# A change to a kernel

A Trainium2 kernel in raw Bass for eight cores. Each change is traced through the code before it is run; then its result is given, and at the end why.

## The inputs

From the reference program:

~~~python
D_MODEL = 1024
BATCH = 1
SEQ = 1024
DEPTH = 1
SSM_EXPAND = 2
SSM_D_INNER = SSM_EXPAND * D_MODEL
SSM_HEAD_DIM = 64
SSM_HEADS = SSM_D_INNER // SSM_HEAD_DIM
SSM_GROUPS = 8
SSM_STATE = 128
SSM_CONV = 4
SSM_CHUNK = 256
SSM_XBC = SSM_D_INNER + 2 * SSM_GROUPS * SSM_STATE
SC_WIDTH = D_MODEL
SC_CONV = 3
D_IN_PROJ = SSM_D_INNER + SSM_XBC + SSM_HEADS + 4 * SC_WIDTH
SPLIT_Z = SSM_D_INNER
SPLIT_XBC = SPLIT_Z + SSM_XBC
SPLIT_DT = SPLIT_XBC + SSM_HEADS
SPLIT_SCB = SPLIT_DT + SC_WIDTH
SPLIT_SCC = SPLIT_SCB + SC_WIDTH
SPLIT_SCX = SPLIT_SCC + SC_WIDTH
N_BRANCH = 2
DN_ALPHA = (2 * DEPTH) ** 0.25
DN_BETA = (8 * DEPTH) ** -0.25
LN_EPS = 1e-5
RMS_EPS = 1e-5
DT_MIN = 1e-3
DT_MAX = 1e-1
kernel_name = "hybrid_ssd_shortconv_gated_merge"
_drawn_inputs = setup_inputs
def setup_inputs(seed: int = 0) -> dict:
    key = jax.random.key(seed)
    ks = jax.random.split(key, 20)
    f32 = jnp.float32
    nrm = lambda k, shape, sc: jax.random.normal(k, shape, f32) * sc
    u_dt = jax.random.uniform(ks[7], (DEPTH, SSM_HEADS), f32)
    dt0 = jnp.exp(u_dt * (math.log(DT_MAX) - math.log(DT_MIN)) + math.log(DT_MIN))
    dt_bias = dt0 + jnp.log(-jnp.expm1(-dt0))
    return {
        "x": nrm(ks[0], (BATCH, SEQ, D_MODEL), 1.0),
        "c": nrm(ks[1], (BATCH, D_MODEL), 1.0),
        "w_mod": nrm(ks[2], (DEPTH, D_MODEL, 3 * D_MODEL), 0.5 * D_MODEL ** -0.5),
        "b_mod": nrm(ks[3], (DEPTH, 3 * D_MODEL), 0.01),
        "w_in": nrm(ks[4], (DEPTH, D_MODEL, D_IN_PROJ), D_MODEL ** -0.5),
        "conv_ssm_w": nrm(ks[5], (DEPTH, SSM_CONV, SSM_XBC), SSM_CONV ** -0.5),
        "conv_ssm_b": nrm(ks[6], (DEPTH, SSM_XBC), 0.01),
        "dt_bias": dt_bias,
        "a_log": jnp.log(jax.random.uniform(ks[8], (DEPTH, SSM_HEADS), f32, 1.0, 16.0)),
        "d_skip": 1.0 + nrm(ks[9], (DEPTH, SSM_HEADS), 0.1),
        "ssm_norm_w": 1.0 + nrm(ks[10], (DEPTH, SSM_D_INNER), 0.1),
        "conv_sc_w": nrm(ks[11], (DEPTH, SC_CONV, SC_WIDTH), SC_CONV ** -0.5),
        "w_branch_a": nrm(ks[12], (DEPTH, SSM_D_INNER, D_MODEL), DN_BETA * SSM_D_INNER ** -0.5),
        "w_branch_b": nrm(ks[13], (DEPTH, SC_WIDTH, D_MODEL), DN_BETA * SC_WIDTH ** -0.5),
        "w_gate": nrm(ks[14], (DEPTH, D_MODEL, N_BRANCH * D_MODEL), D_MODEL ** -0.5),
        "b_gate": nrm(ks[15], (DEPTH, N_BRANCH * D_MODEL), 0.01),
        "w_out": nrm(ks[16], (DEPTH, D_MODEL, D_MODEL), DN_BETA * D_MODEL ** -0.5),
        "ln_g": 1.0 + nrm(ks[17], (DEPTH, D_MODEL), 0.1),
        "ln_b": nrm(ks[18], (DEPTH, D_MODEL), 0.01),
    }
def setup_inputs(seed=0):
    import zlib
    import numpy as np
    out = dict(_drawn_inputs(seed))
    spreads = {}
    factors = {'b_mod': 8.0,
     'conv_ssm_b': 8.0,
     'd_skip': 8.0,
     'ssm_norm_w': 6.386,
     'b_gate': 30.065,
     'ln_b': 5.848}
    for name, (base, spread) in spreads.items():
        noise = np.random.default_rng([zlib.crc32(name.encode()), seed]).standard_normal(out[name].shape)
        drawn = base * np.exp(spread * noise) if base else spread * noise
        out[name] = __import__('jax').numpy.asarray(drawn.astype(out[name].dtype))
    for name, factor in factors.items():
        out[name] = (out[name] * factor).astype(out[name].dtype)
    return out
~~~

## The kernel

This version passes the check below. Parts that the changes do not touch are left out, as marked.

~~~python
import numpy as np
import concourse.bass as bass
from concourse import mybir
F32 = mybir.dt.float32
F32R = mybir.dt.float32r
ALU = mybir.AluOpType
ACT = mybir.ActivationFunctionType
N_CORES = 8
P = 128
SEQ = 1024
D = 1024
KT = D // P
CH = SEQ // P
OWN = SEQ - P
HALF = 512
INNER = 2 * D
GROUPS = 8
GW = INNER // GROUPS
HEADS = 32
HPG = HEADS // GROUPS
HD = INNER // HEADS
HALO = 4
WIN = P + HALO
LN_EPS = 1e-5
RMS_EPS = 1e-5
ALPHA = 2.0 ** 0.25
X_COL = INNER
B_COL = X_COL + INNER
C_COL = B_COL + GROUPS * P
DT_COL = C_COL + GROUPS * P
SCB_COL = DT_COL + HEADS
SCC_COL = SCB_COL + D
SCX_COL = SCC_COL + D
SCG_COL = SCX_COL + D
CONV_W = 0
CONV_B = CONV_W + 4 * 32
SC_W = CONV_B + 32
B_MOD = SC_W + 3 * 8
NORM_W = B_MOD + 16
C_VEC = NORM_W + 16
MASK = C_VEC + 8
N_PAR = MASK + CH
R_DTB, R_ALOG, R_DSKIP, R_GATE = 0, HEADS, 2 * HEADS, 3 * HEADS
R_MOD = R_GATE + 2 * D
R_LNG = R_MOD + D
R_LNB = R_LNG + D
N_ROWS = R_LNB + D
RAW, RING = 3, 5
TAIL_RAW = 4
AHEAD = RING - 1
CV = 2
QUARTERS = 4
QT = KT // QUARTERS
X_BY_SCALAR = 6
MOD_RING = 2
WIN_RING = 3
LO_PARTS = 2
LO_COLS = HALF // LO_PARTS
# ... lines 59 to 86 left out
WINDOWS = ("C", "SCC", "SCX")
N_UNITS = {"first": 2, "P": 1, "Z": 4, "SG": 4, "SB": 4, "GT": 4,
           "WB": 2, "WA": 1, "WO": 2}
WHOLE = ("WB", "WO")
N_TFILLS = {"dt": 2, "dtT": 1, "decay": 1, "T": 2, "A": 1, "state": 1, "y": 1, "yT": 1, "qT": 1, "mT": 1, "gate": 2}
N_OFILLS = {"C": 1, "SCC": 1, "SCX": 1, "Z": 1, "SG": 1, "SB": 1, "GT": 1, "WB": 1, "WA": 1, "WO": 1}
def numbered():
    unit, tfill, ofill = {}, {}, {}
    n = t = o = 0
    for job in schedule():
        unit[job], tfill[job], ofill[job] = n, t, o
        n += N_UNITS.get(job[0], 0)
        t += N_TFILLS.get(job[0], 0)
        if job[0] in ("WB", "WO") and job[1] % 2:
            ofill[job] = ofill[(job[0], job[1] - 1)]
        else:
            o += N_OFILLS.get(job[0], 0)
    return unit, tfill, ofill, n
def tile_kind(i):
    return divmod(i, 3)
def conv_tile(i):
    g, r = tile_kind(i)
    return 16 + g if r == 0 else 2 * g + r - 1
def build(nc, x, par_in, rows_in, w_mod, w_mod_gate, w_dt, w_units, w_windows, out):
# ... lines 111 to 114 left out
    def lo_by_vector(n):
        return n in vector_units
    def slot_before(n):
        return max(m for m in range(n % RING, n, RING) if m not in whole_units)
    def split_count(n):
        return sum(m not in whole_units for m in range(n + 1))
    def lo_value(n):
        return sum(lo_by_vector(m) == lo_by_vector(n) and m not in whole_units for m in range(n + 1))
    top = [1152]
    def place(name, shape, dt=F32, at=None):
        size = (4 * int(np.prod(shape[1:])) + 31) // 32 * 32
        where = top[0] if at is None else at
        if at is None:
            top[0] += size
        return nc.alloc_sbuf_tensor_at(name, shape, dt, offset=where)
    u2 = place("u2", [P, 2, KT, SEQ], F32R)
    u_at = top[0] - 64 * 1024
    w_sc = place("w_sc", [P, 2, QUARTERS, KT // 2, HALF], at=u_at)
    raw = place("raw", [P, RAW, 1024])
    w_hi = place("w_hi", [P, RING, 1024], F32R)
    w_lo = place("w_lo", [P, RING, 1024], F32R)
    w_win = place("w_win", [P, WIN_RING, 1024])
    u_win = place("u_win", [P, KT, WIN])
    cv_at = top[0]
    cv = place("cv", [P, CV, SEQ])
    bt_at = top[0]
    bt = place("bt", [P, CH, P])
    xw_at = top[0]
    xw = place("xw", [P, CH, GW])
    xt_at = top[0]
    xt = place("xt", [P, CH, D])
# ... lines 146 to 149 left out
    acc_g = place("acc_g", [P, D], at=xt_at + 24576)
    v_sc = place("v_sc", [P, KT, P], at=xt_at + 28672)
    h_f = place("h_f", [P, KT, P])
    acc_m = place("acc_m", [P, QUARTERS, HALF], at=cv_at + 4096)
    mod_at = top[0]
    wm = place("wm", [P, MOD_RING, D])
    bg_row = place("bg_row", [P, HALF])
# ... lines 157 to 166 left out
    wdt_raw = place("wdt_raw", [P, KT, HEADS], at=xw_at)
    wdt = place("wdt", [P, KT, 2 * HEADS], F32R, at=xw_at + 1024)
    dt_raw = place("dt_raw", [2 * HEADS, SEQ], at=xw_at + 3072)
    uf = place("uf", [P, 2, HALF], at=cv_at)
    st = place("st", [P, GW])
    dx = place("dx", [P, GW])
    cbm = place("cbm", [P, P])
# ... lines 174 to 177 left out
    ident = place("ident", [P, P])
# ... lines 179 to 181 left out
    ones = place("ones", [P, P])
    par = place("par", [P, N_PAR])
# ... lines 184 to 193 left out
    shift = place("shift", [P, KT])
    scale1 = place("scale1", [P, KT])
    stats = place("stats", [P, 2, 2, 6])
    mv = place("mv", [P, CH, 2])
    rstd = place("rstd", [P, CH])
    shift_x = place("shift_x", [P, CH], at=xw_at + 7424)
# ... lines 200 to 211 left out
    lng_b = place("lng_b", [P, D], at=u_at + 20480)
    lnb_b = place("lnb_b", [P, D], at=u_at + 28672)
    pair = [nc.alloc_psum_tensor(f"pair{k}", [P, SEQ], F32) for k in range(2)]
    tb = [nc.alloc_psum_tensor(f"tb{k}", [P, HALF], F32) for k in range(2)]
    ow = [nc.alloc_psum_tensor(f"ow{k}", [P, HALF], F32) for k in range(2)]
    x_order = [0, 2, 4, 6, 1, 3, 5, *range(7, 2 * KT)]
    u_order = [0, 2, 1, 3, *range(4, 2 * KT)]
    x_ring = [f for f in x_order if f >= 4]
    u_by_vector = (2 * KT - 2, 2 * KT - 1)
    def x_bank(f):
        return (pair[f // 2][:, HALF * (f % 2):HALF * (f % 2 + 1)] if f < 4 else
                (tb[0][:], tb[1][:], ow[0][:])[x_ring.index(f) % 3])
    S = nc.alloc_semaphore
    consts = S("consts")
    par_in_s, heads_in, wdt_in = S("par_in"), S("heads_in"), S("wdt_in")
# ... lines 227 to 230 left out
    uwin_s, uwin_ready = S("u_window_copied"), S("u_window_masked")
# ... lines 232 to 234 left out
    t_filled, t_free = S("t_filled"), [S("t_free0"), S("t_free1")]
    o_free = [S("o_free0"), S("o_free1")]
    ln_s, var_s, root_s, rstd_s = S("ln_steps"), S("variance_and_eps"), S("inverse_root"), S("rstd_ready")
    xn_act, xn_vec = S("x_normed_act"), S("x_normed_vec")
    sc_in = [S(f"w_sc_in{k}") for k in range(2 * QUARTERS)]
    mod_s, mod_sum, mod_ready, gate_s = S("mod_steps"), S("mod_summed"), S("mod_ready"), S("gate_steps")
    x_filled, uf_s, uhi_s, ulo_s, um_s = S("x_filled"), S("u_written"), S("u_hi"), S("u_lo"), S("u_masked")
    ulo_vec, um_vec = S("u_lo_by_vector"), S("u_masked_by_vector")
    tap_s, conv_s, silu_s = S("first_tap"), S("taps_added"), S("tile_ready")
# ... lines 244 to 254 left out
    GT_ORDER = [i for kind, i in jobs if kind == "GT"]
# ... lines 256 to 258 left out
    def raw_slot(n):
        m = n - tail
        if m < 0:
            return n % RAW
        turn = m % (RAW + TAIL_RAW)
        return RAW + turn if turn < TAIL_RAW else (tail - RAW + turn - TAIL_RAW) % RAW
    def raw_loads(n):
        return sum(raw_slot(m) == raw_slot(n) for m in range(n + 1))
    def raw_unit(n):
        slot = raw_slot(n)
        if slot < RAW:
            return raw[:, slot, :].rearrange("p (j c) -> p j c", j=2)
        return raw_tail[:, 2 * (slot - RAW):2 * (slot - RAW) + 2, 0:HALF]
    def hi_unit(n):
        return w_hi[:, n % RING, :].rearrange("p (j c) -> p j c", j=2)
    def lo_unit(n):
        return w_lo[:, n % RING, :].rearrange("p (j c) -> p j c", j=2)
    def last_unit(job):
        return unit[job] + N_UNITS[job[0]] - 1
    def wait_used(eng, job):
        eng.wait_ge(used, last_unit(job) + 1)
    def wait_window(eng, job):
        eng.wait_ge(win_used, win_count(job) + 1)
    def wait_t(eng, t):
        eng.wait_ge(t_filled, t + 1)
    def wait_t_read(eng, t):
        eng.wait_ge(t_free[t % 2], t // 2 + 1)
    def wait_o_read(eng, o):
        eng.wait_ge(o_free[o % 2], o // 2 + 1)
    def wait_lo(eng, n):
        eng.wait_ge(lo_vec if lo_by_vector(n) else lo_pool, lo_value(n))
    def u_lo_value(f):
        upto = u_order[:u_order.index(f) + 1]
        return sum((m in u_by_vector) == (f in u_by_vector) for m in upto)
    def wait_u_lo(eng, f):
        eng.wait_ge(ulo_vec if f in u_by_vector else ulo_s, u_lo_value(f))
    def wait_u(eng, f):
        eng.wait_ge(um_vec if f in u_by_vector else um_s, u_lo_value(f))
    def u_lo(tensor_tensor, eng, p, done, masked):
        f = u_order[p]
        kt, t = divmod(f, 2)
        hs = slice(HALF * t, HALF * (t + 1))
        tensor_tensor(u2[:, 1, kt, hs], uf[:, p % 2, :], u2[:, 0, kt, hs], ALU.subtract).then_inc(done, 1)
        eng.wait_ge(done, u_lo_value(f))
        ends = u2[:, :, kt, hs].rearrange("p a (c n) -> p a c n", c=4)[:, :, :, P - HALO:P]
        mask = par[:, MASK + 4 * t:MASK + 4 * t + 4].unsqueeze(2).unsqueeze(1).broadcast_to([P, 2, 4, HALO])
        tensor_tensor(ends, ends, mask, ALU.mult).then_inc(masked, 1)
    def bg_of(k):
        return bg_last if k == len(GT_ORDER) - 1 else bg_row
    def heads_of(row, g, n=HPG, h0=0):
        return row[:, HPG * g + h0:HPG * g + h0 + n]
    with nc.Block() as block:
        @block.sync
        def _(sp):
            def load_gate_mod(m):
                if m >= MOD_RING:
                    sp.wait_ge(gate_s, m - MOD_RING + 1)
                if m < KT:
                    sp.dma_start(wm[:, m % MOD_RING, :], w_mod_gate[m]).then_inc(mod_in[m % MOD_RING], 16)
                else:
                    sp.dma_start(wm[0:1, m % MOD_RING, :], rows_in[0:1, R_MOD:R_MOD + D]).then_inc(mod_in[m % MOD_RING], 16)
            def load_unit(n):
                if tail <= n < tail + TAIL_RAW:
                    wait_used(sp, ("P", 3 * GROUPS - 1))
                elif n >= RAW:
                    before = n - (RAW + TAIL_RAW if n >= tail else RAW)
                    if before in whole_units:
                        sp.wait_ge(used, before + 1)
                    else:
                        wait_lo(sp, before)
                sp.dma_start(raw_unit(n), w_units[n].rearrange("p (j c) -> p j c", j=2)).then_inc(raw_in[raw_slot(n)], 16)
            def load_x(first, end):
                for c in range(first, end):
                    sp.dma_start(xt[:, c, :], x[P * c:P * (c + 1), :]).then_inc(x_in[c], 16)
            def load_quarter(qd):
                for h in range(2):
                    sp.dma_start(w_sc[:, h, qd, :, :], w_mod[qd, h]).then_inc(sc_in[2 * qd + h], 16)
            sp.dma_start(par[:], par_in).then_inc(par_in_s, 16)
            load_x(0, CH // 2)
            load_quarter(0)
            load_unit(0)
            load_x(4, 5)
            load_unit(1)
            load_x(5, CH)
            for qd in range(1, QUARTERS):
                load_quarter(qd)
            sp.dma_start(wdt_raw[:], w_dt).then_inc(wdt_in, 16)
            sp.dma_start(heads_row[:], rows_in[0:1, 0:R_GATE].partition_broadcast(P).rearrange("p a d -> p (a d)")
                         ).then_inc(heads_in, 16)
            def load_window(job):
                k = win_count(job)
                if k >= WIN_RING:
                    sp.wait_ge(win_used, k - WIN_RING + 1)
                sp.dma_start(w_win[:, k % WIN_RING, :], w_windows[k]).then_inc(win_in[k % WIN_RING], 16)
            gt_loaded = [0]
            def load_gate_bias():
                k = gt_loaded[0]
                gt_loaded[0] += 1
                if k == len(GT_ORDER) - 1:
                    sp.wait_ge(gate_s, KT + 1)
                elif k:
                    wait_o_read(sp, ofill[("GT", GT_ORDER[k - 1])])
                sp.dma_start(bg_of(k)[:],
                             rows_in[0:1, R_GATE + HALF * GT_ORDER[k]:R_GATE + HALF * (GT_ORDER[k] + 1)]
                             .partition_broadcast(P).rearrange("p a d -> p (a d)")).then_inc(bg_in, 16)
# ... lines 364 to 392 left out
        def _(act):
            a_ = nc.scalar
            split = [0]
            def split_hi(upto):
                while split[0] <= min(upto, n_units - 1):
                    n = split[0]
                    split[0] += 1
                    if n in whole_units:
                        continue
                    act.wait_ge(raw_in[raw_slot(n)], 16 * raw_loads(n))
                    if n >= RING:
                        act.wait_ge(used, slot_before(n) + 1)
                    a_.copy(hi_unit(n), raw_unit(n)).then_inc(hi_done, 1)
            def normalise(c):
                act.wait_ge(rstd_s, c // (CH // 2) + 1)
                a_.activation(xt[:, c, :], xt[:, c, :], ACT.Identity, bias=shift_x[:, c:c + 1],
                              scale=rstd[:, c:c + 1]).then_inc(xn_act, 1)
            def u_fill(p):
                f = u_order[p]
                kt, t = divmod(f, 2)
                act.wait_ge(x_filled, x_order.index(f) + 1)
                act.wait_ge(mod_ready, 2 * (kt // QT + 1))
                if p >= 2:
                    wait_u_lo(act, u_order[p - 2])
                    if u_order[p - 2] % 2:
                        act.wait_ge(uwin_s, sum(m % 2 for m in u_order[:p - 1]))
                a_.activation(uf[:, p % 2, :], x_bank(f), ACT.Identity, bias=shift[:, kt:kt + 1],
                              scale=scale1[:, kt:kt + 1]).then_inc(uf_s, 1)
                act.wait_ge(uf_s, p + 1)
                a_.copy(u2[:, 0, kt, HALF * t:HALF * (t + 1)], uf[:, p % 2, :]).then_inc(uhi_s, 1)
                if t:
                    a_.copy(u_win[:, kt, :], uf[:, p % 2, HALF - WIN:HALF]).then_inc(uwin_s, 1)
            for c in range(CH // 2):
                normalise(c)
            split_hi(1)
            for p in range(2):
                u_fill(p)
            for c in range(CH // 2, X_BY_SCALAR):
                normalise(c)
            unit_after = {8: 2, 10: 3, 15: 4}
            for p in range(2, 2 * KT):
                u_fill(p)
                if p in unit_after:
                    split_hi(unit_after[p])
                if p == 13:
                    act.wait_ge(wdt_in, 16)
                    a_.copy(wdt[:, :, 0:HEADS], wdt_raw[:]).then_inc(wdt_hi_s, 1)
            for job in jobs:
                kind, i = job
# ... lines 442 to 446 left out
                elif kind == "dt":
                    act.wait_ge(heads_in, 16)
                    a_.activation(exp_a[:], heads_row[:, R_ALOG:R_ALOG + HEADS], ACT.Exp).then_inc(exp_a_s, 1)
                    for k in range(2):
                        wait_t(act, t + k)
# ... lines 452 to 531 left out
        def _(pool):
# ... lines 533 to 544 left out
            def split_lo(n):
                pool.wait_ge(hi_done, split_count(n))
                for j in range(2):
                    for h in range(LO_PARTS):
                        cs = slice(LO_COLS * h, LO_COLS * (h + 1))
                        last = g_.tensor_tensor(lo_unit(n)[:, j, cs], raw_unit(n)[:, j, cs], hi_unit(n)[:, j, cs],
                                                ALU.subtract)
                last.then_inc(lo_pool, 1)
            roots = [0]
            def inverse_root(out, var, scale, eps, root, done):
                roots[0] += 1
                g_.tensor_scalar(ms[:, 0:root], var, scale, eps, ALU.mult, ALU.add).then_inc(var_s, 1)
                pool.wait_ge(var_s, roots[0])
                g_.tensor_tensor(out, ms[:, 0:root], mhalf[:, 0:root], ALU.pow).then_inc(done, 1)
            def x_rstd(half):
                cs = slice(CH // 2 * half, CH // 2 * (half + 1))
                pool.wait_ge(ln_s, 3 * CH // 2 * (half + 1))
                inverse_root(rstd[:, cs], mv[:, cs, 1], 1.0, LN_EPS, CH // 2, root_s)
            def y_root(g):
                pool.wait_ge(sq_s, g + 1)
                inverse_root(y_rstd[:, g:g + 1], sq[:, g:g + 1], 1.0 / GW, RMS_EPS, 1, y_rstd_s)
            pool.wait_ge(par_in_s, 16)
            x_rstd(0)
            for n in range(2):
                split_lo(n)
            x_rstd(1)
            for p, f in enumerate(u_order):
                if f not in u_by_vector:
                    pool.wait_ge(uhi_s, p + 1)
                    u_lo(g_.tensor_tensor, pool, p, ulo_s, um_s)
                if f == 13:
                    pool.wait_ge(wdt_hi_s, 1)
                    g_.tensor_tensor(wdt[:, :, HEADS:2 * HEADS], wdt_raw[:], wdt[:, :, 0:HEADS], ALU.subtract
                                     ).then_inc(wdt_lo_s, 1)
# ... lines 579 to 582 left out
            for n in range(2, n_units):
# ... lines 584 to 587 left out
                if n in am_at:
                    g = am_at[n]
                    pool.wait_ge(dts, 13)
                    wait_t(pool, tfill[("decay", 0)])
                    if g:
                        wait_t(pool, tfill[("A", g - 1)])
                    for am, a_own in ((am_hi, a_hi), (am_lo, a_lo)):
                        g_.tensor_tensor(am[:], tri[:].unsqueeze(1).broadcast_to([P, HPG, P]),
# ... lines 596 to 600 left out
        def _(dve):
            v = nc.vector
            dve.wait_ge(par_in_s, 16)
            def x_rstd(half):
                cs = slice(CH // 2 * half, CH // 2 * (half + 1))
                dve.wait_ge(root_s, half + 1)
                v.scalar_tensor_tensor(out=shift_x[:, cs], in0=mv[:, cs, 0], scalar=-1.0, in1=rstd[:, cs],
                                       op0=ALU.mult, op1=ALU.mult).then_inc(rstd_s, 1)
            def x_stats(c):
                dve.wait_ge(x_in[c], 16)
                if c >= 2:
                    dve.wait_ge(ln_s, 3 * (c - 1))
                for k in range(2):
                    v.bn_stats(stats[:, c % 2, k, :], xt[:, c, HALF * k:HALF * (k + 1)]).then_inc(ln_s, 1)
                dve.wait_ge(ln_s, 3 * c + 2)
                v.bn_aggr(mv[:, c, :], stats[:, c % 2, :, :].rearrange("p a b -> p (a b)")).then_inc(ln_s, 1)
            def add_mod(qd, k):
                h, j = divmod(k, KT // 2)
                acc, rows, c_k = acc_m[:, qd, :], w_sc[:, h, qd, j, :], par[:, C_VEC + k:C_VEC + k + 1]
                if j == 0:
                    dve.wait_ge(sc_in[2 * qd + h], 16)
                if k == 0:
                    v.tensor_scalar(acc, rows, c_k, None, ALU.mult).then_inc(mod_s, 1)
                else:
                    dve.wait_ge(mod_s, KT * qd + k)
                    v.scalar_tensor_tensor(out=acc, in0=rows, scalar=c_k, in1=acc, op0=ALU.mult, op1=ALU.add
                                           ).then_inc(mod_s, 1)
            def add_gate_mod(m):
                dve.wait_ge(mod_in[m % MOD_RING], 16 * (m // MOD_RING + 1))
                rows = wm[:, m % MOD_RING, :]
                if m:
                    dve.wait_ge(gate_s, m)
                if m == 0:
                    v.tensor_scalar(acc_g[:], rows, par[:, C_VEC:C_VEC + 1], None, ALU.mult).then_inc(gate_s, 1)
                elif m < KT:
                    v.scalar_tensor_tensor(out=acc_g[:], in0=rows, scalar=par[:, C_VEC + m:C_VEC + m + 1], in1=acc_g[:],
                                           op0=ALU.mult, op1=ALU.add).then_inc(gate_s, 1)
                else:
                    v.tensor_tensor(acc_g[0:1, :], acc_g[0:1, :], rows[0:1, :], ALU.add).then_inc(gate_s, 1)
            def split_lo(n):
                dve.wait_ge(hi_done, split_count(n))
                v.tensor_tensor(lo_unit(n), raw_unit(n), hi_unit(n), ALU.subtract).then_inc(lo_vec, 1)
            def mod_columns(qd):
                kts, c0 = slice(QT * qd, QT * (qd + 1)), 2 * QT * qd
                dve.wait_ge(mod_sum, qd + 1)
                v.tensor_tensor(shift[:, kts], ow[1][:, c0:c0 + QT], par[:, B_MOD + c0:B_MOD + c0 + QT], ALU.add
                                ).then_inc(mod_ready, 1)
                v.scalar_tensor_tensor(out=scale1[:, kts], in0=ow[1][:, c0 + QT:c0 + 2 * QT], scalar=1.0,
                                       in1=par[:, B_MOD + c0 + QT:B_MOD + c0 + 2 * QT], op0=ALU.add, op1=ALU.add
                                       ).then_inc(mod_ready, 1)
            for c in range(CH // 2):
                x_stats(c)
            x_rstd(0)
            for k in range(KT):
                add_mod(0, k)
            x_stats(CH // 2)
            mod_columns(0)
            for c in range(CH // 2 + 1, CH):
                x_stats(c)
            x_rstd(1)
            dve.wait_ge(rstd_s, 2)
            for c in range(X_BY_SCALAR, CH):
                v.tensor_scalar(xt[:, c, :], xt[:, c, :], rstd[:, c:c + 1], shift_x[:, c:c + 1], ALU.mult, ALU.add
                                ).then_inc(xn_vec, 1)
            for qd in range(1, QUARTERS):
                for k in range(KT):
                    add_mod(qd, k)
                    if qd > 1 and k == 1:
                        mod_columns(qd - 1)
            mod_columns(QUARTERS - 1)
            for f in u_by_vector:
                p = u_order.index(f)
                dve.wait_ge(uhi_s, p + 1)
                u_lo(v.tensor_tensor, dve, p, ulo_vec, um_vec)
            dve.wait_ge(uwin_s, KT)
            v.tensor_scalar(u_win[:, :, 0:HALO], u_win[:, :, 0:HALO], par[:, MASK + CH - 2:MASK + CH - 1], None, ALU.mult
                            ).then_inc(uwin_ready, 1)
            def dt_steps(t):
                step = [0]
                def done(ins):
                    step[0] += 1
                    ins.then_inc(dts, 1)
# ... lines 683 to 685 left out
                dve.wait_ge(heads_in, 16)
                v.tensor_tensor(dtv[0][:], parts[:, :, 0, :], bias, ALU.add).then_inc(dt_sum_s, 1)
                dve.wait_ge(dt_sum_s, 1)
                v.tensor_tensor(dtv[0][:], parts[:, :, 1, :], dtv[0][:], ALU.add).then_inc(t_free[t % 2], 1)
                wait_t_read(dve, t)
                done(v.scalar_tensor_tensor(out=dtv[1][:], in0=dtv[0][:], scalar=-1.0, in1=dtv[0][:],
# ... lines 692 to 911 left out
        def _(pe):
            mm = nc.tensor.matmul
            tr = nc.tensor.transpose
            def three(bank, s_hi, s_lo, m_hi, m_lo, start, stop):
                mm(bank, s_hi, m_hi, start=start, stop=False)
                mm(bank, s_hi, m_lo, start=False, stop=False)
                return mm(bank, s_lo, m_hi, start=False, stop=stop)
            def tile_part(n, i, h, ks):
                s, hs = n % RING, slice(HALF * h, HALF * (h + 1))
                for k in ks:
                    f = slice(P * k, P * (k + 1))
                    last = three(pair[i % 2][:, hs], w_hi[:, s, f], w_lo[:, s, f], u2[:, 0, k, hs], u2[:, 1, k, hs],
                                 k == 0, k == KT - 1)
                return last
            def unit_block(bank, n, j, hi, lo):
                wait_lo(pe, n)
                for k in (2 * j, 2 * j + 1):
                    s, cs = n % RING, slice(HALF * (k % 2), HALF * (k % 2 + 1))
                    last = three(bank[:], hi[:, k, :], lo[:, k, :], w_hi[:, s, cs], w_lo[:, s, cs], k == 0, k == KT - 1)
                last.then_inc(used, 1)
            def whole_block(bank, n, j, rows):
                pe.wait_ge(raw_in[raw_slot(n)], 16 * raw_loads(n))
                for k in (2 * j, 2 * j + 1):
                    last = mm(bank[:], rows[:, k, :], raw_unit(n)[:, k % 2, :], start=k == 0, stop=k == KT - 1)
                last.then_inc(used, 1)
            def t_bank(t):
                if t >= 2:
                    wait_t_read(pe, t - 2)
                return tb[t % 2]
            def o_bank(o):
                if o >= 2:
                    wait_o_read(pe, o - 2)
                return ow[o % 2]
            def x_transposes(f):
                kt, t = divmod(f, 2)
                pe.wait_ge(xn_act, X_BY_SCALAR if t else CH // 2)
                if t:
                    pe.wait_ge(xn_vec, CH - X_BY_SCALAR)
                if f >= 4 and x_ring.index(f) >= 3:
                    pe.wait_ge(uf_s, u_order.index(x_ring[x_ring.index(f) - 3]) + 1)
                for j in range(4):
                    last = tr(x_bank(f)[:, P * j:P * (j + 1)], xt[:, 4 * t + j, P * kt:P * (kt + 1)], ident[:])
                last.then_inc(x_filled, 1)
            def mod_sums(qd):
                pe.wait_ge(mod_s, KT * (qd + 1))
                if qd:
                    pe.wait_ge(mod_ready, 2 * qd)
                for j in range(2 * QT):
                    last = mm(ow[1][:, 2 * QT * qd + j:2 * QT * qd + j + 1], acc_m[:, qd, P * j:P * (j + 1)], ones[:, 0:1],
                              start=True, stop=True)
                last.then_inc(mod_sum, 1)
            def first_tile(n, f):
                k, h = divmod(f, 2)
                wait_lo(pe, n)
                wait_u(pe, f)
                if k == 0:
                    pe.wait_ge(uf_s, u_order.index(2 * n + h) + 1)
                last = tile_part(n, n, h, (k,))
                if f == 2 * KT - 1:
                    last.then_inc(used, 1)
            pe.wait_ge(consts, 5)
            x_transposes(0)
            mod_sums(0)
            for f in (2, 4, 6):
                x_transposes(f)
            first_tile(0, 0)
            first_tile(1, 0)
            first_tile(0, 2)
            for f in (1, 3):
                x_transposes(f)
            first_tile(1, 2)
            x_transposes(5)
            first_tile(0, 1)
            first_tile(1, 1)
            mod_sums(1)
            first_tile(0, 3)
            first_tile(1, 3)
            for qd in range(1, QUARTERS):
                x_transposes(2 * QT * qd + 3)
                for j in range(2 * QT):
                    f = 2 * QT * qd + j
                    for n in range(2):
                        first_tile(n, f)
                    if qd < QUARTERS - 1:
                        if j == 1:
                            mod_sums(qd + 1)
                        if j < 3:
                            x_transposes(f + 4)
            for job in jobs:
                kind, i = job
                n, t, o = unit[job], tfill[job], ofill[job]
# ... lines 1003 to 1014 left out
                elif kind == "Q":
                    tile_part(unit[("P", i)], i, 1, range(KT)).then_inc(used, 1)
                elif kind == "dtT":
                    bank = t_bank(t)
# ... lines 1019 to 1118 left out
def lay_out_units(w_in, w_gate, w_a, w_b, w_out):
    def stationary(w):
        return [w.reshape(KT, P, P).transpose(1, 0, 2).reshape(P, KT * P)]
    def moving(w):
        return [w[2 * P * j:2 * P * (j + 1)].reshape(2, P, HALF).transpose(1, 0, 2).reshape(P, 2 * HALF)
                for j in range(w.shape[0] // (2 * P))]
    def prefix(i):
        g, r = tile_kind(i)
        c0 = B_COL + P * g if r == 0 else X_COL + GW * g + P * (r - 1)
        return stationary(w_in[:, c0:c0 + P])
    units, windows = [], []
    for kind, i in schedule():
        if kind == "first":
            units += prefix(0) + prefix(1)
        elif kind == "P":
            units += prefix(i)
        elif kind in WINDOWS:
            c0 = {"C": C_COL, "SCC": SCC_COL, "SCX": SCX_COL}[kind] + P * i
            windows += stationary(w_in[:, c0:c0 + P])
        elif kind in ("Z", "SG", "SB"):
            c0 = {"Z": 0, "SG": SCG_COL, "SB": SCB_COL}[kind] + HALF * i
            units += moving(w_in[:, c0:c0 + HALF])
        elif kind == "GT":
            units += moving(w_gate[:, HALF * i:HALF * (i + 1)])
        elif kind == "WB":
            units += moving(w_b[:, HALF * (i // 2):HALF * (i // 2 + 1)])[2 * (i % 2):2 * (i % 2) + 2]
        elif kind == "WA":
            g, b = divmod(i, 2)
            units += moving(w_a[GW * g:GW * (g + 1), HALF * b:HALF * (b + 1)])
        elif kind == "WO":
            units += moving(w_out[:, HALF * (i // 2):HALF * (i // 2 + 1)])[2 * (i % 2):2 * (i % 2) + 2]
    return np.stack(units), np.stack(windows)
def kernel(**inputs):
# ... lines 1152 to 1157 left out
    sc_w = a["conv_sc_w"][0].reshape(3, 8, P).transpose(2, 1, 0).reshape(P, 3 * 8)
    b_mod, w_mod = a["b_mod"][0], a["w_mod"][0]
    b_shift, b_scale = columns(b_mod[0:D]), columns(b_mod[D:2 * D])
    quarter = lambda row, qd: slice(row + QT * P * qd, row + QT * P * (qd + 1))
    w_sc = np.stack([np.concatenate([w_mod[:, quarter(0, qd)], w_mod[:, quarter(D, qd)]], 1)
                     .reshape(2, KT // 2, P, HALF).transpose(0, 2, 1, 3) for qd in range(QUARTERS)])
    b_sc = [b[:, QT * qd:QT * (qd + 1)] for qd in range(QUARTERS) for b in (b_shift, b_scale)]
    rows = np.concatenate([a["dt_bias"][0], a["a_log"][0], a["d_skip"][0], a["b_gate"][0], b_mod[2 * D:],
                           a["ln_g"][0], a["ln_b"][0]])[None]
    w_in = a["w_in"][0]
    w_dt = w_in[:, DT_COL:DT_COL + HEADS].reshape(KT, P, HEADS).transpose(1, 0, 2)
    units, windows = lay_out_units(w_in, a["w_gate"][0], a["w_branch_a"][0], a["w_branch_b"][0], a["w_out"][0])
# ... lines 1170 to 1172 left out
    for core in range(N_CORES):
# ... lines 1174 to 1176 left out
        par = np.concatenate([conv_w, columns(a["conv_ssm_b"][0]), sc_w, *b_sc,
                              columns(a["ssm_norm_w"][0]), columns(a["c"][0]), mask], 1)
# ... lines 1179 to 1181 left out
    given = {name: nc.dram_tensor(name, value.shape, F32, kind="ExternalInput").ap() for name, value in in_maps[0].items()}
    out = nc.dram_tensor("out", (P, D), F32, kind="ExternalOutput").ap()
# ... lines 1184 to 1188 left out
~~~

## The check

Each version is built for the chip and then run in the instruction-level simulator with its race detector on. The run must end, and the outputs must be finite and agree with the reference within bounds. A version can fail by a data race, a semaphore race, a deadlock, NaN or inf, wrong values, a read of memory that it has not written, or a refusal by the build. The simulator fills memory that was never written with NaN and refuses most reads of bytes that still belong to an earlier tile. The race detector takes semaphore waits and drains, with what follows from them, as order. Queue order serves between TensorE's matmuls and transposes, except in the row-tile case below; on another engine it does not order a compute instruction's write after an earlier compute instruction's read, whatever the distance. It also counts as data races, when nothing orders them, two engines on one PSUM bank and 32-partition quadrant, reads included; two matmuls from different row tiles of one tiling mode into one bank and quadrant; and two Pool instructions in which different Q7 cores both read or both write the same 16 partitions, the cores being counted from each operand's start partition. A wait on an engine's compute instruction covers its earlier compute instructions. Most reads of SBUF or PSUM bytes last written under another tensor's name are refused, padding included.

## Change 1, to the kernel above

~~~diff
--- before.py
+++ after.py
@@ -44,13 +44,12 @@
 R_MOD = R_GATE + 2 * D
 R_LNG = R_MOD + D
 R_LNB = R_LNG + D
-N_ROWS = R_LNB + D
+R_C = R_LNB + D
+N_ROWS = R_C + D
 RAW, RING = 3, 5
 TAIL_RAW = 4
 AHEAD = RING - 1
 CV = 2
-QUARTERS = 4
-QT = KT // QUARTERS
 X_BY_SCALAR = 6
 MOD_RING = 2
 WIN_RING = 3
@@ -129,7 +128,7 @@
         return nc.alloc_sbuf_tensor_at(name, shape, dt, offset=where)
     u2 = place("u2", [P, 2, KT, SEQ], F32R)
     u_at = top[0] - 64 * 1024
-    w_sc = place("w_sc", [P, 2, QUARTERS, KT // 2, HALF], at=u_at)
+    w_sc = place("w_sc", [P, 2, KT, D], at=u_at)
     raw = place("raw", [P, RAW, 1024])
     w_hi = place("w_hi", [P, RING, 1024], F32R)
     w_lo = place("w_lo", [P, RING, 1024], F32R)
@@ -150,7 +149,8 @@
     acc_g = place("acc_g", [P, D], at=xt_at + 24576)
     v_sc = place("v_sc", [P, KT, P], at=xt_at + 28672)
     h_f = place("h_f", [P, KT, P])
-    acc_m = place("acc_m", [P, QUARTERS, HALF], at=cv_at + 4096)
+    c_row = place("c_row", [1, D], at=bt_at)
+    b_scale1 = place("b_scale1", [P, KT], at=xw_at + 7488)
     mod_at = top[0]
     wm = place("wm", [P, MOD_RING, D])
     bg_row = place("bg_row", [P, HALF])
@@ -167,7 +167,7 @@
     wdt_raw = place("wdt_raw", [P, KT, HEADS], at=xw_at)
     wdt = place("wdt", [P, KT, 2 * HEADS], F32R, at=xw_at + 1024)
     dt_raw = place("dt_raw", [2 * HEADS, SEQ], at=xw_at + 3072)
-    uf = place("uf", [P, 2, HALF], at=cv_at)
+    uf = place("uf", [P, 2, SEQ], at=cv_at)
     st = place("st", [P, GW])
     dx = place("dx", [P, GW])
     cbm = place("cbm", [P, P])
@@ -212,15 +212,10 @@
     lng_b = place("lng_b", [P, D], at=u_at + 20480)
     lnb_b = place("lnb_b", [P, D], at=u_at + 28672)
     pair = [nc.alloc_psum_tensor(f"pair{k}", [P, SEQ], F32) for k in range(2)]
-    tb = [nc.alloc_psum_tensor(f"tb{k}", [P, HALF], F32) for k in range(2)]
-    ow = [nc.alloc_psum_tensor(f"ow{k}", [P, HALF], F32) for k in range(2)]
-    x_order = [0, 2, 4, 6, 1, 3, 5, *range(7, 2 * KT)]
-    u_order = [0, 2, 1, 3, *range(4, 2 * KT)]
-    x_ring = [f for f in x_order if f >= 4]
-    u_by_vector = (2 * KT - 2, 2 * KT - 1)
-    def x_bank(f):
-        return (pair[f // 2][:, HALF * (f % 2):HALF * (f % 2 + 1)] if f < 4 else
-                (tb[0][:], tb[1][:], ow[0][:])[x_ring.index(f) % 3])
+    tbs = nc.alloc_psum_tensor("tbs", [P, SEQ], F32)
+    tb = [tbs[:, HALF * k:HALF * (k + 1)] for k in range(2)]
+    ows = nc.alloc_psum_tensor("ows", [P, SEQ], F32)
+    ow = [ows[:, HALF * k:HALF * (k + 1)] for k in range(2)]
     S = nc.alloc_semaphore
     consts = S("consts")
     par_in_s, heads_in, wdt_in = S("par_in"), S("heads_in"), S("wdt_in")
@@ -235,9 +230,9 @@
     t_filled, t_free = S("t_filled"), [S("t_free0"), S("t_free1")]
     o_free = [S("o_free0"), S("o_free1")]
     ln_s, var_s, root_s, rstd_s = S("ln_steps"), S("variance_and_eps"), S("inverse_root"), S("rstd_ready")
-    xn_act, xn_vec = S("x_normed_act"), S("x_normed_vec")
-    sc_in = [S(f"w_sc_in{k}") for k in range(2 * QUARTERS)]
-    mod_s, mod_sum, mod_ready, gate_s = S("mod_steps"), S("mod_summed"), S("mod_ready"), S("gate_steps")
+    xn_act, xn_vec, xn_pool = S("x_normed_act"), S("x_normed_vec"), S("x_normed_pool")
+    sc_in, c_in, c_bank_s = [S(f"w_sc_in{k}") for k in range(KT)], S("c_row_in"), S("c_broadcast")
+    mod_ready, gate_s, b1_s = S("mod_ready"), S("gate_steps"), S("scale_bias_plus_one")
     x_filled, uf_s, uhi_s, ulo_s, um_s = S("x_filled"), S("u_written"), S("u_hi"), S("u_lo"), S("u_masked")
     ulo_vec, um_vec = S("u_lo_by_vector"), S("u_masked_by_vector")
     tap_s, conv_s, silu_s = S("first_tap"), S("taps_added"), S("tile_ready")
@@ -287,19 +282,15 @@
         eng.wait_ge(o_free[o % 2], o // 2 + 1)
     def wait_lo(eng, n):
         eng.wait_ge(lo_vec if lo_by_vector(n) else lo_pool, lo_value(n))
-    def u_lo_value(f):
-        upto = u_order[:u_order.index(f) + 1]
-        return sum((m in u_by_vector) == (f in u_by_vector) for m in upto)
-    def wait_u_lo(eng, f):
-        eng.wait_ge(ulo_vec if f in u_by_vector else ulo_s, u_lo_value(f))
-    def wait_u(eng, f):
-        eng.wait_ge(um_vec if f in u_by_vector else um_s, u_lo_value(f))
-    def u_lo(tensor_tensor, eng, p, done, masked):
-        f = u_order[p]
-        kt, t = divmod(f, 2)
+    def u_lo(tensor_tensor, eng, kt, t, done, masked):
         hs = slice(HALF * t, HALF * (t + 1))
-        tensor_tensor(u2[:, 1, kt, hs], uf[:, p % 2, :], u2[:, 0, kt, hs], ALU.subtract).then_inc(done, 1)
-        eng.wait_ge(done, u_lo_value(f))
+        eng.wait_ge(uhi_s, kt + 1)
+        parts = LO_PARTS if t == 0 else 1
+        for part in range(parts):
+            cs = slice(HALF * t + HALF // parts * part, HALF * t + HALF // parts * (part + 1))
+            last = tensor_tensor(u2[:, 1, kt, cs], uf[:, kt % 2, cs], u2[:, 0, kt, cs], ALU.subtract)
+        last.then_inc(done, 1)
+        eng.wait_ge(done, kt + 1)
         ends = u2[:, :, kt, hs].rearrange("p a (c n) -> p a c n", c=4)[:, :, :, P - HALO:P]
         mask = par[:, MASK + 4 * t:MASK + 4 * t + 4].unsqueeze(2).unsqueeze(1).broadcast_to([P, 2, 4, HALO])
         tensor_tensor(ends, ends, mask, ALU.mult).then_inc(masked, 1)
@@ -330,18 +321,17 @@
             def load_x(first, end):
                 for c in range(first, end):
                     sp.dma_start(xt[:, c, :], x[P * c:P * (c + 1), :]).then_inc(x_in[c], 16)
-            def load_quarter(qd):
-                for h in range(2):
-                    sp.dma_start(w_sc[:, h, qd, :, :], w_mod[qd, h]).then_inc(sc_in[2 * qd + h], 16)
+            def load_mod(kt):
+                for a in range(2):
+                    sp.dma_start(w_sc[:, a, kt, :], w_mod[kt, a]).then_inc(sc_in[kt], 16)
             sp.dma_start(par[:], par_in).then_inc(par_in_s, 16)
-            load_x(0, CH // 2)
-            load_quarter(0)
+            sp.dma_start(c_row[:], rows_in[0:1, R_C:R_C + D]).then_inc(c_in, 16)
+            load_x(0, CH)
             load_unit(0)
-            load_x(4, 5)
+            load_mod(0)
             load_unit(1)
-            load_x(5, CH)
-            for qd in range(1, QUARTERS):
-                load_quarter(qd)
+            for kt in range(1, KT):
+                load_mod(kt)
             sp.dma_start(wdt_raw[:], w_dt).then_inc(wdt_in, 16)
             sp.dma_start(heads_row[:], rows_in[0:1, 0:R_GATE].partition_broadcast(P).rearrange("p a d -> p (a d)")
                          ).then_inc(heads_in, 16)
@@ -407,34 +397,29 @@
                 act.wait_ge(rstd_s, c // (CH // 2) + 1)
                 a_.activation(xt[:, c, :], xt[:, c, :], ACT.Identity, bias=shift_x[:, c:c + 1],
                               scale=rstd[:, c:c + 1]).then_inc(xn_act, 1)
-            def u_fill(p):
-                f = u_order[p]
-                kt, t = divmod(f, 2)
-                act.wait_ge(x_filled, x_order.index(f) + 1)
-                act.wait_ge(mod_ready, 2 * (kt // QT + 1))
-                if p >= 2:
-                    wait_u_lo(act, u_order[p - 2])
-                    if u_order[p - 2] % 2:
-                        act.wait_ge(uwin_s, sum(m % 2 for m in u_order[:p - 1]))
-                a_.activation(uf[:, p % 2, :], x_bank(f), ACT.Identity, bias=shift[:, kt:kt + 1],
+            def u_fill(kt):
+                act.wait_ge(x_filled, kt + 1)
+                act.wait_ge(mod_ready, 2 * kt + 2)
+                if kt >= 2:
+                    act.wait_ge(ulo_s, kt - 1)
+                    act.wait_ge(ulo_vec, kt - 1)
+                    act.wait_ge(uwin_s, kt - 1)
+                a_.activation(uf[:, kt % 2, :], tbs[:], ACT.Identity, bias=shift[:, kt:kt + 1],
                               scale=scale1[:, kt:kt + 1]).then_inc(uf_s, 1)
-                act.wait_ge(uf_s, p + 1)
-                a_.copy(u2[:, 0, kt, HALF * t:HALF * (t + 1)], uf[:, p % 2, :]).then_inc(uhi_s, 1)
-                if t:
-                    a_.copy(u_win[:, kt, :], uf[:, p % 2, HALF - WIN:HALF]).then_inc(uwin_s, 1)
+                act.wait_ge(uf_s, kt + 1)
+                a_.copy(u2[:, 0, kt, :], uf[:, kt % 2, :]).then_inc(uhi_s, 1)
+                a_.copy(u_win[:, kt, :], uf[:, kt % 2, SEQ - WIN:SEQ]).then_inc(uwin_s, 1)
             for c in range(CH // 2):
                 normalise(c)
-            split_hi(1)
-            for p in range(2):
-                u_fill(p)
+            split_hi(0)
             for c in range(CH // 2, X_BY_SCALAR):
                 normalise(c)
-            unit_after = {8: 2, 10: 3, 15: 4}
-            for p in range(2, 2 * KT):
-                u_fill(p)
-                if p in unit_after:
-                    split_hi(unit_after[p])
-                if p == 13:
+            for kt in range(KT):
+                u_fill(kt)
+                if kt == 0:
+                    split_hi(1)
+                if kt == KT - 1:
+                    split_hi(2)
                     act.wait_ge(wdt_in, 16)
                     a_.copy(wdt[:, :, 0:HEADS], wdt_raw[:]).then_inc(wdt_hi_s, 1)
             for job in jobs:
@@ -565,14 +550,16 @@
                 inverse_root(y_rstd[:, g:g + 1], sq[:, g:g + 1], 1.0 / GW, RMS_EPS, 1, y_rstd_s)
             pool.wait_ge(par_in_s, 16)
             x_rstd(0)
-            for n in range(2):
-                split_lo(n)
             x_rstd(1)
-            for p, f in enumerate(u_order):
-                if f not in u_by_vector:
-                    pool.wait_ge(uhi_s, p + 1)
-                    u_lo(g_.tensor_tensor, pool, p, ulo_s, um_s)
-                if f == 13:
+            pool.wait_ge(rstd_s, 2)
+            g_.tensor_scalar(xt[:, CH - 1, :], xt[:, CH - 1, :], rstd[:, CH - 1:CH], shift_x[:, CH - 1:CH], ALU.mult, ALU.add
+                             ).then_inc(xn_pool, 1)
+            split_lo(0)
+            for kt in range(KT):
+                u_lo(g_.tensor_tensor, pool, kt, 0, ulo_s, um_s)
+                if kt == 0:
+                    split_lo(1)
+                if kt == KT - 1:
                     pool.wait_ge(wdt_hi_s, 1)
                     g_.tensor_tensor(wdt[:, :, HEADS:2 * HEADS], wdt_raw[:], wdt[:, :, 0:HEADS], ALU.subtract
                                      ).then_inc(wdt_lo_s, 1)
@@ -614,17 +601,14 @@
                     v.bn_stats(stats[:, c % 2, k, :], xt[:, c, HALF * k:HALF * (k + 1)]).then_inc(ln_s, 1)
                 dve.wait_ge(ln_s, 3 * c + 2)
                 v.bn_aggr(mv[:, c, :], stats[:, c % 2, :, :].rearrange("p a b -> p (a b)")).then_inc(ln_s, 1)
-            def add_mod(qd, k):
-                h, j = divmod(k, KT // 2)
-                acc, rows, c_k = acc_m[:, qd, :], w_sc[:, h, qd, j, :], par[:, C_VEC + k:C_VEC + k + 1]
-                if j == 0:
-                    dve.wait_ge(sc_in[2 * qd + h], 16)
-                if k == 0:
-                    v.tensor_scalar(acc, rows, c_k, None, ALU.mult).then_inc(mod_s, 1)
-                else:
-                    dve.wait_ge(mod_s, KT * qd + k)
-                    v.scalar_tensor_tensor(out=acc, in0=rows, scalar=c_k, in1=acc, op0=ALU.mult, op1=ALU.add
-                                           ).then_inc(mod_s, 1)
+            def add_mod(kt):
+                dve.wait_ge(sc_in[kt], 32)
+                if kt == 0:
+                    dve.wait_ge(c_bank_s, 1)
+                    dve.wait_ge(b1_s, 1)
+                for a, start, total in ((0, par[:, B_MOD + kt:B_MOD + kt + 1], shift), (1, b_scale1[:, kt:kt + 1], scale1)):
+                    v.tensor_tensor_reduce(out=w_sc[:, a, kt, :], in0=w_sc[:, a, kt, :], in1=ows[:], scale=1.0, scalar=start,
+                                           op0=ALU.mult, op1=ALU.add, accum_out=total[:, kt:kt + 1]).then_inc(mod_ready, 1)
             def add_gate_mod(m):
                 dve.wait_ge(mod_in[m % MOD_RING], 16 * (m // MOD_RING + 1))
                 rows = wm[:, m % MOD_RING, :]
@@ -640,38 +624,22 @@
             def split_lo(n):
                 dve.wait_ge(hi_done, split_count(n))
                 v.tensor_tensor(lo_unit(n), raw_unit(n), hi_unit(n), ALU.subtract).then_inc(lo_vec, 1)
-            def mod_columns(qd):
-                kts, c0 = slice(QT * qd, QT * (qd + 1)), 2 * QT * qd
-                dve.wait_ge(mod_sum, qd + 1)
-                v.tensor_tensor(shift[:, kts], ow[1][:, c0:c0 + QT], par[:, B_MOD + c0:B_MOD + c0 + QT], ALU.add
-                                ).then_inc(mod_ready, 1)
-                v.scalar_tensor_tensor(out=scale1[:, kts], in0=ow[1][:, c0 + QT:c0 + 2 * QT], scalar=1.0,
-                                       in1=par[:, B_MOD + c0 + QT:B_MOD + c0 + 2 * QT], op0=ALU.add, op1=ALU.add
-                                       ).then_inc(mod_ready, 1)
-            for c in range(CH // 2):
+            v.tensor_scalar(b_scale1[:], par[:, B_MOD + KT:B_MOD + 2 * KT], 1.0, None, ALU.add).then_inc(b1_s, 1)
+            for c in range(CH // 2 + 1):
                 x_stats(c)
             x_rstd(0)
-            for k in range(KT):
-                add_mod(0, k)
-            x_stats(CH // 2)
-            mod_columns(0)
             for c in range(CH // 2 + 1, CH):
                 x_stats(c)
             x_rstd(1)
             dve.wait_ge(rstd_s, 2)
-            for c in range(X_BY_SCALAR, CH):
+            for c in range(X_BY_SCALAR, CH - 1):
                 v.tensor_scalar(xt[:, c, :], xt[:, c, :], rstd[:, c:c + 1], shift_x[:, c:c + 1], ALU.mult, ALU.add
                                 ).then_inc(xn_vec, 1)
-            for qd in range(1, QUARTERS):
-                for k in range(KT):
-                    add_mod(qd, k)
-                    if qd > 1 and k == 1:
-                        mod_columns(qd - 1)
-            mod_columns(QUARTERS - 1)
-            for f in u_by_vector:
-                p = u_order.index(f)
-                dve.wait_ge(uhi_s, p + 1)
-                u_lo(v.tensor_tensor, dve, p, ulo_vec, um_vec)
+            for kt in range(KT):
+                add_mod(kt)
+                for m in {0: [0], 1: []}.get(kt, [kt - 1]):
+                    u_lo(v.tensor_tensor, dve, m, 1, ulo_vec, um_vec)
+            u_lo(v.tensor_tensor, dve, KT - 1, 1, ulo_vec, um_vec)
             dve.wait_ge(uwin_s, KT)
             v.tensor_scalar(u_win[:, :, 0:HALO], u_win[:, :, 0:HALO], par[:, MASK + CH - 2:MASK + CH - 1], None, ALU.mult
                             ).then_inc(uwin_ready, 1)
@@ -942,61 +910,35 @@
                 if o >= 2:
                     wait_o_read(pe, o - 2)
                 return ow[o % 2]
-            def x_transposes(f):
-                kt, t = divmod(f, 2)
-                pe.wait_ge(xn_act, X_BY_SCALAR if t else CH // 2)
-                if t:
-                    pe.wait_ge(xn_vec, CH - X_BY_SCALAR)
-                if f >= 4 and x_ring.index(f) >= 3:
-                    pe.wait_ge(uf_s, u_order.index(x_ring[x_ring.index(f) - 3]) + 1)
-                for j in range(4):
-                    last = tr(x_bank(f)[:, P * j:P * (j + 1)], xt[:, 4 * t + j, P * kt:P * (kt + 1)], ident[:])
+            def x_transposes(kt):
+                if kt:
+                    pe.wait_ge(uf_s, kt)
+                for c in range(CH):
+                    if kt == 0 and c % 4 == 0:
+                        pe.wait_ge(xn_act, X_BY_SCALAR if c else CH // 2)
+                    if kt == 0 and c == X_BY_SCALAR:
+                        pe.wait_ge(xn_vec, CH - 1 - X_BY_SCALAR)
+                        pe.wait_ge(xn_pool, 1)
+                    last = tr(tbs[:, P * c:P * (c + 1)], xt[:, c, P * kt:P * (kt + 1)], ident[:])
                 last.then_inc(x_filled, 1)
-            def mod_sums(qd):
-                pe.wait_ge(mod_s, KT * (qd + 1))
-                if qd:
-                    pe.wait_ge(mod_ready, 2 * qd)
-                for j in range(2 * QT):
-                    last = mm(ow[1][:, 2 * QT * qd + j:2 * QT * qd + j + 1], acc_m[:, qd, P * j:P * (j + 1)], ones[:, 0:1],
-                              start=True, stop=True)
-                last.then_inc(mod_sum, 1)
-            def first_tile(n, f):
-                k, h = divmod(f, 2)
+            def first_tile(n, k):
                 wait_lo(pe, n)
-                wait_u(pe, f)
-                if k == 0:
-                    pe.wait_ge(uf_s, u_order.index(2 * n + h) + 1)
-                last = tile_part(n, n, h, (k,))
-                if f == 2 * KT - 1:
+                for h in range(2):
+                    pe.wait_ge(um_vec if h else um_s, k + 1)
+                    last = tile_part(n, n, h, (k,))
+                if k == KT - 1:
                     last.then_inc(used, 1)
             pe.wait_ge(consts, 5)
+            pe.wait_ge(c_in, 16)
+            for h in range(2):
+                last = mm(ow[h], ones[0:1, :], c_row[0:1, HALF * h:HALF * (h + 1)], start=True, stop=True)
+            last.then_inc(c_bank_s, 1)
             x_transposes(0)
-            mod_sums(0)
-            for f in (2, 4, 6):
-                x_transposes(f)
-            first_tile(0, 0)
-            first_tile(1, 0)
-            first_tile(0, 2)
-            for f in (1, 3):
-                x_transposes(f)
-            first_tile(1, 2)
-            x_transposes(5)
-            first_tile(0, 1)
-            first_tile(1, 1)
-            mod_sums(1)
-            first_tile(0, 3)
-            first_tile(1, 3)
-            for qd in range(1, QUARTERS):
-                x_transposes(2 * QT * qd + 3)
-                for j in range(2 * QT):
-                    f = 2 * QT * qd + j
-                    for n in range(2):
-                        first_tile(n, f)
-                    if qd < QUARTERS - 1:
-                        if j == 1:
-                            mod_sums(qd + 1)
-                        if j < 3:
-                            x_transposes(f + 4)
+            for k in range(KT):
+                if k < KT - 1:
+                    x_transposes(k + 1)
+                for n in range(2):
+                    first_tile(n, k)
             for job in jobs:
                 kind, i = job
                 n, t, o = unit[job], tfill[job], ofill[job]
@@ -1158,12 +1100,10 @@
     sc_w = a["conv_sc_w"][0].reshape(3, 8, P).transpose(2, 1, 0).reshape(P, 3 * 8)
     b_mod, w_mod = a["b_mod"][0], a["w_mod"][0]
     b_shift, b_scale = columns(b_mod[0:D]), columns(b_mod[D:2 * D])
-    quarter = lambda row, qd: slice(row + QT * P * qd, row + QT * P * (qd + 1))
-    w_sc = np.stack([np.concatenate([w_mod[:, quarter(0, qd)], w_mod[:, quarter(D, qd)]], 1)
-                     .reshape(2, KT // 2, P, HALF).transpose(0, 2, 1, 3) for qd in range(QUARTERS)])
-    b_sc = [b[:, QT * qd:QT * (qd + 1)] for qd in range(QUARTERS) for b in (b_shift, b_scale)]
+    w_sc = w_mod[:, 0:2 * D].reshape(D, 2, KT, P).transpose(2, 1, 3, 0)
+    b_sc = [b_shift, b_scale]
     rows = np.concatenate([a["dt_bias"][0], a["a_log"][0], a["d_skip"][0], a["b_gate"][0], b_mod[2 * D:],
-                           a["ln_g"][0], a["ln_b"][0]])[None]
+                           a["ln_g"][0], a["ln_b"][0], a["c"][0]])[None]
     w_in = a["w_in"][0]
     w_dt = w_in[:, DT_COL:DT_COL + HEADS].reshape(KT, P, HEADS).transpose(1, 0, 2)
     units, windows = lay_out_units(w_in, a["w_gate"][0], a["w_branch_a"][0], a["w_branch_b"][0], a["w_out"][0])
~~~

### Trace

1. Hunks in diff order.
- Constants: `R_C` is added to the row vector and `QUARTERS`/`QT` go.
- SBUF: `w_sc` becomes `[P, 2, KT, D]` at `u_at`; `c_row` is at `bt_at`, `b_scale1` at `xw_at + 7488`; `acc_m` goes; `uf` grows to `[P, 2, SEQ]` at `cv_at`.
- PSUM: `tb0/tb1` become halves of `tbs`, `ow0/ow1` halves of `ows`; the x ring tables go.
- Semaphores: `xn_pool`, `c_in`, `c_bank_s`, `b1_s` come; `mod_s`, `mod_sum` go; `sc_in` is per kt.
- `u_lo` works on (kt, t), with waits `kt + 1`.
- sync: the load order changes and there are two DMAs per `sc_in[kt]`.
- scalar: `u_fill(kt)` covers 1024 columns; `split_hi` moves.
- gpsimd: normalises chunk 7; the order of `split_lo` and `u_lo` changes.
- vector: `tensor_tensor_reduce` replaces the accumulated rows and PE sums.
- tensor: broadcasts c into `ows`; transposes go into `tbs`; there is a new first-tile loop.
- host: `w_sc`, `b_sc` and `rows` are laid out again.

2. Does the new `w_sc` fit over `u2` safely? `u2` takes 2·8·1024·4 = 65536 bytes and `u_at` is its start. `w_sc[:, a, kt]` lies at a·32768 + kt·4096, exactly the bytes of `u2[:, a, kt]`. Before writing `u2[:, 0, kt]`, ACT does `act.wait_ge(mod_ready, 2 * kt + 2)`: 2 for kt 0, 8 for kt 3, 16 for kt 7. Both reduces of that kt, with their in-place outputs, are then done. The lo halves are written by Pool and DVE after `eng.wait_ge(uhi_s, kt + 1)`, which follows that wait. Reads of `u2` come after writes under its own name, so the overlay holds.

3. Other overlays. `uf` is 2·4096 = 8192 bytes, the size of `cv`. `c_row` needs 4096 bytes, the size of `bt`, so it does not touch `xw`. In `xw`, `dt_raw` ends at 7168, `shift_x` covers 7424 to 7456 and `b_scale1` covers 7488 to 7520, below 8192. Lines 200 to 211 are left out and may place other small tensors there. None of the new names moves `top[0]`, so there is no growth.

4. Can the first write of `cv` hit a pending `uf` read? The last `uf` slot is kt 7, slot 1, which is now cv slot 1; before, it was the second half of cv slot 0. Reads by Pool and DVE are covered for any engine that waits on `used`: `first_tile(0, 7)` first waits `um_s >= 8` and `um_vec >= 8`. The `u_win` copy is ACT's own read, signalled by `uwin_s`. DVE waits `uwin_s >= KT` before its tap work. The lines writing `cv` are left out. The former last copy also read cv bytes, in slot 0, so its ordering lay on that slot. Tile 1 comes later on the same queue, and an order established for an engine's tile 0 write carries forward.

5. Are the modulation values right? The host gives `w_sc` as [KT, 2, P, D], with partition = output column 128·kt + p and free axis = the input index. `mm(ow[h], ones[0:1, :], c_row[...])` puts c[j] on all 128 partitions, 512 columns per bank and two banks. `c_in` and `consts` are waited first. The reduce gives sum(w·c) starting from `par[:, B_MOD + kt]` for shift and from `b_scale1`, bias plus 1, for scale. `b_sc = [b_shift, b_scale]` puts scale at B_MOD + 8, where `b_scale1` reads it. That equals the old formula. The array `rows` now ends in c at `R_C`, 1024 values.

6. Is the reduce legal? `in0` is SBUF, `in1` is PSUM: one PSUM tensor input, as the Trainium skill's PSUM page demands, since a second would read as zeros. The output is SBUF and the start value is an SBUF pointer scalar. The two-bank read resembles ACT's read of `tbs[:]`. The Trainium skill does not say whether this builder call accepts a pointer start, so that is left to the builder. `sc_in[kt]` takes 16 from each of two DMAs, and the wait is for 32, so both have landed.

7. PSUM ownership. DVE reads `ows` until `add_mod(7)`. The next PE write there is an `o_bank(0)` or `o_bank(1)` fill, for which `o_bank` adds no wait. `first_tile(*, 7)` waits `um_vec >= 8`, issued by DVE after `add_mod(7)`, and that covers it. For `tbs`, `x_transposes(kt)` waits `uf_s >= kt`: 1 for kt 1, 4 for kt 4, 7 for kt 7, each time after ACT's read. The first `t_bank` fill follows `um_s >= 8`, hence `uhi_s >= 8` and the kt 7 read. Transposes no longer touch `pair`, so its accumulations stay uncleared.

8. Normalisation. Chunks 0 to 5 are on ACT, 6 on DVE, 7 on Pool. At kt 0 PE waits `xn_act` 4 at c = 0, 6 at c = 4, then `xn_vec` 7 − 6 = 1 and `xn_pool` 1 at c = 6. Pool waits `rstd_s >= 2`, which gives `shift_x` and, through DVE's `root_s` wait, `rstd`. DVE's statistics reads of chunk 7 ended before Pool's `ln_s >= 24`.

9. With the split units gone from between the two `x_rstd` calls, does the second overwrite `ms` during the first `pow`? Pool queue order would not order it. The second call waits `ln_s >= 24`; DVE issues `x_stats(5)` to `x_stats(7)` after `x_rstd(0)`, which waited `root_s >= 1`. So the first pow has completed.

10. Is there a cycle of waits?
- Start: Pool x_rstd(0), x_rstd(1) and chunk 7 need DVE stats only. PE broadcasts c before x_transposes(0). DVE `add_mod(0)` then gives `mod_ready` 2. ACT fills kt 0, then `split_hi(1)` supplies Pool's `split_lo(1)`.
- kt 1: DVE runs `u_lo(0)`, then `add_mod(1)`; ACT needs `mod_ready` 4 and `x_filled` 2. PE issued `x_transposes(1)` before first_tile(0, 0), so it does not depend on those tiles.
- kt 3: ACT needs `ulo_vec` 2, from `u_lo(1)` issued after `add_mod(2)`. Slot 1 is free then.
- kt 7: `ulo_vec` 6 comes from `u_lo(5)` after `add_mod(6)`, and `mod_ready` 16 from the next `add_mod(7)`. Then `u_lo(6)`, `u_lo(7)`.
No loop appears. Units 3 and 4 are no longer split before the jobs; the job code's split calls are left out, but `split_hi` catches up from its counter.

11. `u_lo` pieces. Pool's t 0 subtract is two pieces of 256 columns, only the second incrementing; a wait on it covers the first. DVE uses one piece of 512. The mask waits `kt + 1`, and each engine's counter rises once per kt. ACT's reuse of a `uf` slot waits `ulo_s`, `ulo_vec` and `uwin_s` at kt − 1, so all readers of kt − 2 are finished.

12. Later users of `xt`: `acc_g` sits on chunk 6. DVE writes it after `u_lo(7, 1)`, whose `uhi_s >= 8` follows `x_filled >= 8`, so the transposes have read it. `c_row` is read by PE before everything else; overwriters of `bt` that depend on later PE results are covered.

13. Weighing: no printed line yields a fault. The riskiest new access is the write of `u2[:, 0, kt]` over `w_sc`, closed by `act.wait_ge(mod_ready, 2 * kt + 2)`. The remaining doubt lies in the builder's acceptance of the reduce and in unseen placements. The forecast is a pass.

Verdict before the run: it passes the check (chance of passing: 80 in 100).

### Result

The version passed the check. It also gave the right result on a Trainium2 chip.

## Why change 1 passed

A near version failed with a data race:

~~~text
RaceCondition: Single-core race (core 0)
WRITE(wdt_raw_88) without proper synchronization with prior op READ(c_row_67) which is PE instruction #1, but this WRITE is only synchronized with PE instructions through #0. The current op is SDMA packets on HWDGE queue of SP (qSPDynamicHW) engines 0,1,2,3,4,5,6,7,8,9,10,11,12,13,14,15 (#28 on engine 0).
Prior Instruction I-2595 :  PE Matmult wait:S[c_row_in]>=16 out=[dt.float32@ows_set:[[1024, 128], [1, 512]]] in=[dt.float32@c_row_67_set:[[1024, 1], [1, 512]], dt.float32@ones_103_set:[[128, 1], [1, 128]]] start_tensor_calc=True stop_tensor_calc=True tile_size=(32, 128) tile_position=(0, 0) 
[cut]
~~~

From that version to this one:

~~~diff
--- before.py
+++ after.py
@@ -150,6 +150,6 @@
     v_sc = place("v_sc", [P, KT, P], at=xt_at + 28672)
     h_f = place("h_f", [P, KT, P])
-    c_row = place("c_row", [1, D], at=xw_at)
-    b_scale1 = place("b_scale1", [P, KT], at=xw_at + 4096)
+    c_row = place("c_row", [1, D], at=bt_at)
+    b_scale1 = place("b_scale1", [P, KT], at=xw_at + 7488)
     mod_at = top[0]
     wm = place("wm", [P, MOD_RING, D])
~~~

The easiest place to break is the new `c_row`, laid over memory that other names use later. Before `sp.dma_start(wdt_raw[:], w_dt)`, the SP stream has no printed wait: `load_unit(0)` and `load_unit(1)` have n below `RAW`, and the loads of `xt` and `w_sc` wait for nothing. So that write may land at any time relative to PE's `mm(ow[h], ones[0:1, :], c_row[...])`.

In the near version `c_row` was at `xw_at`. Its first 1024 bytes are `wdt_raw`, at `xw_at` too (8·32·4 bytes). The message names exactly this pair: WRITE(wdt_raw_88) by SP's queue against READ(c_row_67) by PE instruction #1. That is the first broadcast matmul (h = 0): it carries the wait on `c_row_in`, and only it reads the first 1024 bytes of `c_row`, since the second reads from byte 2048 on. The write is synchronised with PE only through #0, so nothing orders it after that matmul.

Here `c_row = place("c_row", [1, D], at=bt_at)` takes 4096 bytes, all of `bt` and none of `xw`. `b_scale1` at `xw_at + 7488` also clears `dt_raw`, which covers 3072 to 7168; its old place at 4096 did not. The message does not name that second overlap.

The writers of `bt` are in left-out lines. The print does not show what orders them after PE's first matmuls; the passing run reports no race there. The rule is the checker's: only waits and drains, with what follows from them, order a DMA's write after a PE read. The overlap itself comes from the code.

The trace in hindsight. The forecast was right. Step 3 decided it for the near fault: `c_row` needs 4096 bytes "so it does not touch `xw`". It never named the unguarded load of `wdt_raw` as the danger, and step 13 ranked the `u2` over `w_sc` overlay first; that overlay is sound.

Step 10 is false in "chunk 7 need DVE stats only": chunk 7 also waits `pool.wait_ge(rstd_s, 2)`, which DVE raises in `x_rstd` after `root_s`. The no-cycle finding stands.

Steps 3, 4, 10 and 12 rested partly on left-out lines: other placements at `xw_at`, the `cv` writers, the later splits and the `bt` writers. Step 6 left the builder's acceptance of a pointer start in `tensor_tensor_reduce` open; the result settles it, and the chip run gave the right result.

To carry over. When a change places a short-lived buffer over reused SBUF bytes, list every other name on those bytes and check that each writer of a name used later, above all a DMA issued early with no wait, is ordered after the buffer's last read.
